# A change to a kernel

A Trainium2 kernel in raw Bass. Each change is traced through the code before it is run; then its result is given, and at the end why.

## The inputs

From the reference program:

~~~python
D_MODEL = 2048
BATCH = 1
SEQ = 256
DEPTH = 1
GRID_W = 64
D_MIX = D_MODEL
NH_A = 4
DH_A = D_MIX // 2 // NH_A
W_A = NH_A * DH_A
NH_B = 8
DH_B = (D_MIX - W_A) // NH_B
W_B = NH_B * DH_B
CHUNK = 64
WIN_ROWS_MAX = 8
WIN_COLS = 16
D_FF = ((8 * D_MODEL // 3 + 255) // 256) * 256
CONV_W = 3
N_MOD = 6
N_GATES = 4 * NH_A
IN_SIZES = (W_A, W_A, W_A, W_A, N_GATES, W_B, W_B, W_B)
IN_COLS = sum(IN_SIZES)
IN_SPLITS = tuple(int(s) for s in np.cumsum(IN_SIZES)[:-1])
EPS = 1e-6
HEAD_DIM = 64
A_Q_HEADS = 16
A_KV_HEADS = 4
A_GROUP = A_Q_HEADS // A_KV_HEADS
WINDOW = 128
B_HEADS = 16
BLOCK = 128
D_FF_2 = ((8 * D_MODEL // 3 + 255) // 256) * 256
A_Q_W = A_Q_HEADS * HEAD_DIM
A_KV_W = A_KV_HEADS * HEAD_DIM
B_W = B_HEADS * HEAD_DIM
IN_SPLITS_2 = (A_Q_W, A_KV_W, A_KV_W, B_W, B_W, B_W, D_MODEL, D_MODEL)
IN_WIDTH = sum(IN_SPLITS_2)
IN_OFFSETS = tuple(int(o) for o in np.cumsum(IN_SPLITS_2)[:-1])
_drawn_inputs = setup_inputs
def setup_inputs(seed=0):
    out = dict(first_inputs(seed))
    for name, value in second_inputs(seed + 1).items():
        if name != "x":
            out[name + "_2"] = value
    return out
def setup_inputs(seed=0):
    import zlib
    import numpy as np
    out = dict(_drawn_inputs(seed))
    spreads = {}
    factors = {'g_norm1': 7.778,
     'g_head_a': 8.0,
     'rpb': 8.0,
     'g_norm2': 7.418,
     'conv_b': 8.0,
     'norm_mix_g_2': 5.243,
     'sink_logits_2': 20.412,
     'norm_ffn_g_2': 4.088,
     'norm_final_g_2': 7.626}
    for name, (base, spread) in spreads.items():
        noise = np.random.default_rng([zlib.crc32(name.encode()), seed]).standard_normal(out[name].shape)
        drawn = base * np.exp(spread * noise) if base else spread * noise
        out[name] = __import__('jax').numpy.asarray(drawn.astype(out[name].dtype))
    for name, factor in factors.items():
        out[name] = (out[name] * factor).astype(out[name].dtype)
    return out
~~~

## The kernel

This version passes the check below. Parts that the changes do not touch are left out, as marked.

~~~python
from contextlib import ExitStack
import concourse.bass as bass
from concourse import mybir
F32 = mybir.dt.float32
F32R = mybir.dt.float32r
I32 = mybir.dt.int32
ALU = mybir.AluOpType
ACT = mybir.ActivationFunctionType
AX_X = mybir.AxisListType.X
P = 128
S = 256
ST = S // P
CW = 512
KB = 2
RING = 4
# ... lines 16 to 21 stand in the diff
        self.kts = w.shape[0] // P
        self.nb = self.kts // KB
        self.chunks, self.block0, self.chunk0 = chunks, block0, chunk0
        self.col0, self.col_e, self.col_i, self.rot = col0, col_e, col_i, rot
        assert (2 * self.nb) % RING == 0 and block0 % RING == 0
    def block(self, i, e, j):
        return self.block0 + e * self.nb + j + i * (2 * self.nb)
    def kt(self, j):
        return (j + self.rot) % self.nb * KB
    def slot(self, e, j):
# ... lines 32 to 36 left out
    def chunk(self, i, e):
        return self.chunk0 + e + i * 2
    def bank(self, e):
        return (self.chunk0 + e) % 2
    def col(self, i, e):
        return self.col0 + e * self.col_e + i * self.col_i
def walk(eng, chunks, step, cut=0):
    step(0, 0, True)
    pairs = (chunks - 1) // 2
# ... lines 46 to 52 stand in the diff
                step(i + 1, 0, False, True)
        with eng.Fori(cut, pairs) as i:
            step(i, 1, False)
            step(i + 1, 0, False)
    if chunks % 2 == 0:
        step((chunks - 1) // 2, 1, False)
def walk_unrolled(eng, chunks, step):
    for c in range(chunks):
        step(c // 2, c % 2, c == 0)
def two_blocks(nc, x, c, w_ada, b_ada, g_norm1, w_in, b_gates, g_head_a, rpb, w_out, g_norm2, w_up,
               conv_w, conv_b, w_down, g_final, norm_mix_g_2, w_in_2, sink_logits_2, w_branch_a_2,
               w_branch_b_2, w_out_2, norm_ffn_g_2, w_ffn_in_2, w_ffn_down_2, norm_final_g_2, out):
    D = x.shape[2]
    DT = D // P
    F = w_down.shape[1]
    FT = F // P
    HA = b_gates.shape[1] // 4
    DA = g_head_a.shape[1] // HA
    WA = HA * DA
    HB = rpb.shape[1]
    RR, RC = rpb.shape[2], rpb.shape[3]
    GW = 64
    GR = S // GW
    WC = 16
    DB = WA // HB
    HS, HK, DH = 16, 4, 64
    NJ = GR + 2
    w_ada, w_in, w_out, w_up, w_down = w_ada[0], w_in[0], w_out[0], w_up[0], w_down[0]
# ... lines 81 to 84 left out
    gemms = []
    def gemm(w, chunks, col0=0, col_e=CW, col_i=2 * CW, rot=0):
# ... lines 87 to 91 left out
    g_in_a = gemm(w_in, 3 * WA // CW)
    g_in_b = gemm(w_in, 3 * WA // CW, col0=GATES0 + 4 * HA)
    g_in_o = gemm(w_in, WA // CW, col0=3 * WA)
    g_out = gemm(w_out, D // CW, rot=WA // P // KB)
    g_up = gemm(w_up, 2 * F // CW, col_e=F, col_i=CW)
    g_down = gemm(w_down, D // CW)
    N_QKV2 = HS * DH + 2 * HK * DH + 3 * HS * DH
    g_in2a = gemm(w_in_2, N_QKV2 // CW)
    g_in2b = gemm(w_in_2, 2 * D // CW, col0=N_QKV2)
    g_bra = gemm(w_branch_a_2, D // CW)
    g_brb = gemm(w_branch_b_2, D // CW)
    g_out2 = gemm(w_out_2, D // CW)
    g_up2 = gemm(w_ffn_in_2, 2 * F // CW, col_e=F, col_i=CW)
    g_down2 = gemm(w_ffn_down_2, D // CW)
    ctx = ExitStack()
    def sb(name, shape, dt=F32, scope=ctx):
        return scope.enter_context(nc.sbuf_tensor(name, shape, dt))
# ... lines 109 to 114 stand in the diff
        xres = sb("xres", [P, ST, D])
        h_hi = sb("h_hi", [P, DT, S], F32R)
        h_lo = sb("h_lo", [P, DT, S], F32R)
        gate2 = sb("gate2", [P, D])
        ident = sb("ident", [P, P])
# ... lines 120 to 132 stand in the diff
        wg_hi = sb("wg_hi", [P, DT, P], F32R, scope=s0)
        wg_lo = sb("wg_lo", [P, DT, P], F32R, scope=s0)
        s0.close()
        s1 = ExitStack()
        proj = sb("proj", [P, ST, 7 * WA], scope=s1)
# ... lines 138 to 144 stand in the diff
        flip = sb("flip", [P, P], scope=s1)
# ... lines 146 to 153 stand in the diff
        vrows = proj[0:104, 1, 1536:1536 + 3 * P].rearrange("p (a b) -> p a b", a=3)
        wg = proj[:, 1, 2048:2048 + DT * 4 * HA].rearrange("p (t n) -> p t n", t=DT)
        def gate_columns(w):
            return w[:, :, :].rearrange("p t (y h) -> p t y h", y=4)[:, :, :, 0:HA]
        accf = acc.rearrange("p a b -> p (a b)")
# ... lines 159 to 166 left out
        na_bias = gate2[:, 0:4 * NJ * GW].rearrange(
            "p (b j c) -> p b j c", b=4, j=NJ)
        xt1 = proj[:, :, QB0 + WA:QB0 + 2 * WA].rearrange("p t (b n) -> p b t n", b=2)
# ... lines 170 to 173 left out
        a_hi = sb("a_hi", [P, FT, S], F32R, scope=s2)
        a_lo = sb("a_lo", [P, FT, S], F32R, scope=s2)
        ff = sb("ff", [P, 2, ST, CW], scope=s2)
        hf_ff = ff[:, 0].rearrange("p b (a s) -> p b a s", a=2)
        g4 = ff[:, 1].rearrange("p t (a s) -> p (t a) s", a=2)
        s2.close()
# ... lines 180 to 186 stand in the diff
        m_hi = sb("m_hi", [P, DT, S], F32R, scope=s4)
        m_lo = sb("m_lo", [P, DT, S], F32R, scope=s4)
        s4.close()
        gp = [ctx.enter_context(nc.psum_tensor(f"gp{i}", [P, ST, CW], F32)) for i in range(2)]
        tp = ctx.enter_context(nc.psum_tensor("tp", [P, 4, CW], F32))
        raw_landed = [sem(f"raw_landed{i}") for i in range(RING)]
        hi_ready = sem("hi_ready")
        lo_ready = sem("lo_ready")
# ... lines 195 to 201 stand in the diff
        mod_rows = sem("mod_rows")
        mod_ready = sem("mod_ready")
        x_landed = [sem(f"x_landed{i}") for i in range(ST)]
        vec_landed = sem("vec_landed")
# ... lines 206 to 217 left out
        x_final = sem("x_final")
# ... lines 219 to 228 left out
        dve_chain = sem("dve_chain")
# ... lines 230 to 238 left out
        ml_s = sem("ml_s")
# ... lines 240 to 249 left out
        na_bias_landed = [sem(f"na_bias_landed{i}") for i in range(4)]
# ... lines 251 to 253 left out
        na_s = sem("na_s")
# ... lines 255 to 271 left out
        gain_landed = sem("gain_landed")
        gain_used = sem("gain_used")
        sink_landed = sem("sink_landed")
# ... lines 275 to 279 left out
        sw_max = sem("sw_max")
# ... lines 281 to 292 left out
        sk_suf = sem("sk_suf")
        sk_arg = sem("sk_arg")
        sk_exp = sem("sk_exp")
        sk_a = sem("sk_a")
# ... lines 297 to 303 left out
        PART2 = 4 * DT
        PART2B = PART2 + 6 * 12
        PART2C = PART2B + 2 * 4
        K1 = DT - 4
# ... lines 308 to 313 stand in the diff
        LAG = RING - 1
        SW0 = 7
        SK0 = SW0 + HS + 5
        SK1 = SK0 + 9
        SK_END = SK1 + HS + 5
        assert SK_END + LAG <= g_in2b.chunks * g_in2b.nb
# ... lines 320 to 332 left out
        SW = carve(7424, 64).rearrange("p (b a n) -> p b a n", b=2, a=4)
# ... lines 334 to 357 left out
        def _(sp):
            def load(g, i, e, j):
                b = g.block(i, e, j)
                if not isinstance(b, int) or b >= RING:
                    sp.wait_ge(lo_ready, b - (RING - 1))
# ... lines 363 to 373 stand in the diff
            sp.dma_start(xres[:, 0, :], x[0, 0:P, :]).then_inc(x_landed[0], 16)
            sp.dma_start(xres[:, 1, :], x[0, P:S, :]).then_inc(x_landed[1], 16)
            for k in range(2):
                for p in range(4):
                    sp.dma_start(ada_first[:, 4 * k + p, :],
                                 w_ada[k * P:(k + 1) * P, p * ADA_W:(p + 1) * ADA_W]
                                 ).then_inc(ada1_landed[4 * k + p], 16)
            prime(g_in_a)
            with sp.Fori(1, DT // 2) as i:
                for k in range(2):
                    for p in range(4):
                        sp.wait_ge(ada_summed, i * 8 + (4 * k + p - 7))
# ... lines 386 to 468 stand in the diff
                sp.dma_start(out[0, t * P:(t + 1) * P, q * (D // 2):(q + 1) * (D // 2)],
                             xres[:, t, q * (D // 2):(q + 1) * (D // 2)]).then_inc(out_landed, 16)
            sp.wait_ge(out_landed, 16 * 2 * ST)
        @block.gpsimd
        def _(pool):
# ... lines 474 to 481 left out
            pool.dma_start(accf[0:1, :], b_ada[0:1, 0:2 * D]).then_inc(acc_bias[0], 16)
# ... lines 483 to 485 left out
            with nc.allow_non_contiguous_dma(reason="gate columns"):
                pool.dma_start(wg, w_in.rearrange("(t p) n -> p t n", p=P)[:, :, GATES0:GATES0 + 4 * HA]
                               ).then_inc(wg_landed, 16)
                pool.dma_start(bg[:, :], b_gates[0].rearrange("(y h) -> h y", h=HA)).then_inc(wg_landed, 16)
# ... lines 490 to 500 left out
                                    base=0, pattern=[[-1, P]], channel_multiplier=1
                                    ).then_inc(const_ready, 1)
            link(nc.gpsimd.memset(ga1, 0.0))
            pool.dma_start(ga1[0:1, :], b_ada[0:1, 2 * D:3 * D]).then_inc(acc_bias[1], 16)
# ... lines 505 to 511 stand in the diff
                    pred(v[:, :, 0:GW - WC], ALU.is_ge, NEG, WC // 2 - (GW - 1), [[0, NJ], [1, GW - WC]], 1)
                    right = v[:, :, WC:GW]
# ... lines 514 to 531 stand in the diff
                nd = ND[:, a:a + n]
                link(nc.gpsimd.iota(NDI[:, a:a + n].bitcast(I32), [[1, n]], base=base, channel_multiplier=-1))
                link(nc.gpsimd.tensor_copy(nd, NDI[:, a:a + n].bitcast(I32)))
                pred(nd, ALU.is_ge, NEG, -base, [[-1, n]], 1)
# ... lines 536 to 547 left out
            for h in range(HS):
                pool.wait_ge(sk_exp, h + 1)
                av = AA[:, h % 2].rearrange("p (a b) -> p a b", a=3)[:, 0:3:2, :]
                nc.gpsimd.tensor_tensor(av, av, M2, ALU.mult).then_inc(sk_a, 1)
            def step_b(i, e, first):
                for t in range(ST):
                    pool.wait_ge(drained[t], g_brb.chunk(i, e) + 1)
                    m = gates2[:, t, bass.ds(g_brb.col(i, e), CW)]
# ... lines 556 to 561 stand in the diff
            def split(g, i, e, j):
                b, s = g.block(i, e, j), g.slot(e, j)
                act.wait_ge(raw_landed[s], 16 * (g.turn(i, e, j) + 1))
                if not isinstance(b, int) or b >= RING:
# ... lines 566 to 570 left out
            def stream(g, drain, side=None, each=None, nxt=None, tail=None, unrolled=False):
                def step(i, e, first):
                    for j in range(g.nb):
                        if not (first and j < RING):
                            split(g, i, e, j)
                        if j == RING - 1 and not first:
                            drain(i if e else i - 1, 1 - e)
                        if each:
                            each(i, e, j, first)
                    if side and not first and e == 0:
                        side(i - 1)
                (walk_unrolled if unrolled else walk)(act, g.chunks, step)
                if nxt:
                    prime(nxt, range(RING - 1 if tail else RING))
                if tail:
                    chunk_done(g, (g.chunks - 1) // 2, (g.chunks - 1) % 2)
                    tail()
                    prime(nxt, (RING - 1,))
                drain((g.chunks - 1) // 2, (g.chunks - 1) % 2)
            def chunk_done(g, i, e):
                act.wait_ge(block_used, g.done(i, e))
            def drain_proj(g, dst, col0):
                def drain(i, e):
                    chunk_done(g, i, e)
                    nc.scalar.copy(dst[:, 0, bass.ds(col0 + i * 2 * CW + e * CW, CW)], gp[g.bank(e)][:, 0, :]
                                   ).then_inc(drained[0], 1)
                return drain
            def square(n, c, x_ready):
                for t in range(ST):
# ... lines 600 to 605 left out
                    nc.scalar.activation(junk[:, :], xres[:, t, c * CW:(c + 1) * CW], ACT.Square,
                                         accum_out=ssq[:, t, c:c + 1]).then_inc(sq_ready, 1)
            def root(n):
                act.wait_ge(ms_ready, n + 1)
                nc.scalar.activation(stat[:, 4:6], stat[:, 2:4], ACT.Sqrt).then_inc(rms_ready, 1)
            def added(g, c, done0):
                return lambda t: act.wait_ge(x_final, done0 + ST * c + t + 1)
            def drained_to(g, c):
                return lambda t: act.wait_ge(drained[t], g.chunk0 + c + 1)
            def high(full0, base, src):
                for kp in range(NP8):
                    act.wait_ge(h_full, full0 + kp + 1)
                    nc.scalar.copy(h_hi[:, 2 * kp:2 * kp + 2, :], src[:, kp % 2]).then_inc(h_high, 1)
            def high_direct(base, kps, dst, scale=None):
                for kp in kps:
                    act.wait_ge(xt_ready, base + kp + 1)
                    src = tp[:, kp % 4, :].rearrange("p (a s) -> p a s", a=2)
# ... lines 623 to 630 left out
            def rows(tile, r, vec, landed=vec_landed):
                n = vec.shape[0] // P
                act.dma_start(vrows[r:r + n, tile, :], vec.rearrange("(t p) -> t p", p=P)
                               ).then_inc(landed, 16)
# ... lines 635 to 667 left out
            def mlstm(k):
# ... lines 669 to 684 left out
                if part == 2:
                    act.wait_ge(ml_arg, h + 1)
                    act.wait_ge(gc_ready, 1)
                    for a, n, t, q in ((0, 256, 0, 0), (256, 128, 1, 0), (384, 128, 0, 2), (512, 256, 1, 2)):
                        nc.scalar.activation(ml_e[:, a:a + n], ml_e[:, a:a + n], ACT.Exp,
                                             bias=gcol[:, t, q, h:h + 1]).then_inc(ml_exp, 1)
# ... lines 691 to 703 left out
            def neighbours(k):
# ... lines 705 to 710 left out
                if 0 <= n < HB:
# ... lines 712 to 714 left out
                    for t in range(ST):
                        nc.scalar.activation(na_sc[:, n % 2, t], tp[:, 1, t * S:(t + 1) * S], ACT.Exp,
                                             bias=nst[:, n % 2, 0, t:t + 1],
# ... lines 718 to 784 left out
            def early(n, base, x_ready, scale):
                def each(i, e, j, first):
                    c_ = 2 * i + e - 1
                    if j == 7 and not first:
                        square(n, c_, x_ready(c_))
                        high_direct(base, (2 * c_, 2 * c_ + 1), h_hi, scale)
                return each
# ... lines 792 to 822 left out
            def mixers(k):
# ... lines 824 to 828 left out
                if SW0 <= k < SK0:
                    h = k - SW0
                    if h < HS:
# ... lines 832 to 834 left out
                        for t, (a, n) in enumerate(((0, P), (P, S))):
                            nc.scalar.activation(SC[:, h % 2, a:a + n], SC[:, h % 2, a:a + n], ACT.Exp,
                                                 bias=SW[:, h % 2, 1, t:t + 1],
                                                 accum_out=SW[:, h % 2, 2, t:t + 1])
                        nc.scalar.activation(SW[:, h % 2, 3, 0:2], SW[:, h % 2, 1, 0:2], ACT.Exp,
                                             bias=sink[:, h:h + 1]).then_inc(sw_exp, 1)
# ... lines 841 to 850 left out
                if SK0 <= k < SK0 + 8:
                    n = k - SK0
                    act.wait_ge(q2_t, 6 + n + 1)
                    src = tp[:, n % 4, :].rearrange("p (a s) -> p a s", a=2)
# ... lines 855 to 929 left out
            xs = xres[:, 1, 0:D // 2]
            nc.scalar.activation(xs, xs, ACT.Identity, scale=rstd[:, 5, 1:2]).then_inc(half_out[2], 1)
        @block.tensor
        def _(pe):
            mm = nc.tensor.matmul
            def stream(g, hi, lo, kt0, ready, side=None, each=None, unrolled=False):
                def step(i, e, first):
                    if not (first and g.chunk0 < 2):
                        for t in range(ST):
                            pe.wait_ge(drained[t], g.chunk(i, e) - 1)
                    for j in range(g.nb):
                        pe.wait_ge(lo_ready, g.block(i, e, j) + 1)
                        if first:
                            ready(j)
                        s = g.slot(e, j)
                        for k in range(KB):
                            kt, n = g.kt(j) + k, j * KB + k
                            for t in range(ST):
                                ps = slice(t * P, (t + 1) * P)
                                o = gp[g.bank(e)][:, t, :]
                                mm(o, hi[:, kt0 + kt, ps], w_hi[:, s, k, :], start=n == 0, stop=False)
                                mm(o, hi[:, kt0 + kt, ps], w_lo[:, s, k, :], start=False, stop=False)
                                last = mm(o, lo[:, kt0 + kt, ps], w_hi[:, s, k, :], start=False,
                                          stop=n == g.kts - 1)
                        last.then_inc(block_used, 1)
                        if side and e == 0 and not first and j == 2:
                            side(i - 1)
                        if each:
                            each(i, e, j, first)
                (walk_unrolled if unrolled else walk)(pe, g.chunks, step)
# ... lines 960 to 1077 left out
            def neighbours(k):
                n = k
                if 0 <= n < HB:
# ... lines 1081 to 1087 left out
                    for q in range(2):
                        for t in range(ST):
                            col = QB0 + q * WA + n * DB
# ... lines 1091 to 1116 left out
                if 0 <= n < HB:
# ... lines 1118 to 1120 left out
                    for kk in range(ST):
                        col = QB0 + 2 * WA + n * DB
# ... lines 1123 to 1157 left out
            def early(base, x_ready):
                def each(i, e, j, first):
                    c_ = 2 * i + e - 1
                    if j == 3 and not first:
                        transpose_in(base, (2 * c_, 2 * c_ + 1), xres, 0, x_ready(c_))
                return each
# ... lines 1164 to 1190 left out
            def mixers(k):
                if k < 6:
# ... lines 1193 to 1200 left out
                    for a in range(2):
                        for t in range(ST):
                            src = (proj2[:, t, QA2 + (2 * n + a) * P:QA2 + (2 * n + a + 1) * P] if n < 4 else
# ... lines 1204 to 1232 left out
                if SK0 <= k < SK0 + 8:
# ... lines 1234 to 1238 left out
                    col = (QS2 if n < 4 else KS2) + 2 * (n % 4) * P
# ... lines 1240 to 1293 left out
        def _(dve):
# ... lines 1295 to 1304 left out
            def stream(g, drain, side=None, each=None, before=None, nxt=None, tail=None, early=None,
                       unrolled=False):
                def step(i, e, first, extra=False):
                    for j in range(g.nb):
                        if before:
                            before(i, e, j, first)
                        if not (first and j < RING):
                            split(g, i, e, j)
                        if j == RING - 1 and not first:
                            drain(i if e else i - 1, 1 - e)
                        if each:
                            each(i, e, j, first)
                        if early and (first or extra):
                            early(i, e, j, first)
                    if side and not first and e == 0:
                        side(i - 1)
                if unrolled:
                    walk_unrolled(dve, g.chunks, step)
                else:
                    walk(dve, g.chunks, step, CUT if early else 0)
                if nxt:
                    prime(nxt, range(RING - 1 if tail else RING))
                if tail:
                    tail()
                    prime(nxt, (RING - 1,))
                drain((g.chunks - 1) // 2, (g.chunks - 1) % 2)
# ... lines 1331 to 1369 left out
            def low_direct(base, kps, hi, lo, scale=None):
                for kp in kps:
                    dve.wait_ge(h_high, base + kp + 1)
                    src = tp[:, kp % 4, :].rearrange("p (a s) -> p a s", a=2)
# ... lines 1374 to 1386 left out
            def add_ada(a, ring, k, dst):
                V.scalar_tensor_tensor(dst, ring, c_act[:, bass.ds(k, 1)], dst, ALU.mult, ALU.add
                                       ).then_inc(ada_summed, 1)
            dve.wait_ge(silu_ready, 1)
            dve.wait_ge(acc_bias[0], 16)
            def ada_part1(i, k2, peeled):
                for p in range(4):
                    dve.wait_ge(ada1_landed[4 * k2 + p], i * 16 + 16)
                    if not (peeled and k2 == 0):
                        dve.wait_ge(ada_summed, i * 8 + (4 * k2 + p - 3))
# ... lines 1397 to 1417 left out
            V.memset(stat[:, 8:9], 0.0).then_inc(mod_ready, 1)
            handover(0, HB_NORM0, hf, mod[:, 1, :], mod[:, 0, :])
            def ada2(k0):
                def each(i, e, j, first):
                    if first and k0 == 0:
                        if j in (2, 3):
                            return
                        j -= 2 if j > 3 else 0
# ... lines 1426 to 1432 stand in the diff
                        if j == 2:
# ... lines 1434 to 1440 stand in the diff
                def hook(i, e, j, first):
                    k = (2 * i + e) * g.nb + j - LAG
                    if k >= 0:
                        part(k)
# ... lines 1445 to 1447 left out
            def mlstm_before(k):
# ... lines 1449 to 1457 left out
                if k >= ML0 and h < HA and part == 2:
                    dve.wait_ge(ml_s, h + 1)
# ... lines 1460 to 1466 left out
            def mlstm_after(k):
# ... lines 1468 to 1474 left out
                if k == 2:
# ... lines 1476 to 1478 left out
                    V.tensor_tensor(fg, ga_t[:, 0:2, :], ga_t[:, 2:4, :], ALU.add).then_inc(gm_ready, 1)
# ... lines 1480 to 1504 left out
                if k == ML0 + HA * ML_H:
                    dve.wait_ge(ml_sq, 2 * HA)
# ... lines 1507 to 1512 left out
            stream(g_in_b, drain_proj(g_in_b, proj, QB0), each=in_b_each, before=at(g_in_b, mlstm_before),
                   nxt=g_in_o, unrolled=True)
            def neighbours_before(k):
                n = k - 1
                if 0 <= n < HB:
                    dve.wait_ge(na_s, n + 1)
# ... lines 1519 to 1529 left out
            def na_low():
                for kp in range(4):
                    sl = slice(HB + 2 * kp, HB + 2 * kp + 2)
                    dve.wait_ge(na_hi, kp + 1)
                    V.tensor_tensor(h_lo[:, sl, :].rearrange("p a (t s) -> p a t s", t=2), na_out(kp),
                                    h_hi[:, sl, :].bitcast(F32).rearrange("p a (t s) -> p a t s", t=2),
# ... lines 1536 to 1546 stand in the diff
            dve.wait_ge(ml_rms, 1)
            link(V.reciprocal(hcol[:, 2, :], hcol[:, 2, :]))
            for t in range(ST):
                dve.wait_ge(ml_rms, 2 + t)
                for h in range(HA):
                    ht = proj[:, t, h * DA:(h + 1) * DA]
                    last = V.scalar_tensor_tensor(ht, ht, hcol[:, 2, 2 * h + t:2 * h + t + 1],
# ... lines 1554 to 1556 left out
            def drain_gated(g, gate, buf, done0):
                def drain(i, e):
                    chunk_done(g, i, e)
                    c_ = 2 * i + e
                    if c_ >= 2:
                        dve.wait_ge(x_final, done0 + 2 * (c_ - 1))
                    for t in range(ST):
                        V.tensor_tensor(buf[:, e, t, :], gp[g.bank(e)][:, t, :], gate[:, bass.ds(g.col(i, e), CW)],
                                        ALU.mult).then_inc(drained[t], 1)
                return drain
            def spread(dst, b0):
                for b in range(2):
                    V.tensor_copy(dst[:, b * 2 * CW:(b + 1) * 2 * CW],
                                  tp[:, 2 * b:2 * b + 2, :].rearrange("p t n -> p (t n)")).then_inc(mod_ready, 1)
                dve.wait_ge(mod_ready, b0 + 2)
            def out_each(i, e, j, first):
                c_ = 2 * i + e
                if first and j == 4:
# ... lines 1575 to 1583 stand in the diff
                if c_ == 3 and j == 7:
                    dve.wait_ge(mod_sum, 4)
                    V.tensor_copy(srow[:, :], tp[0:2 * DT, 3, 0:P]).then_inc(mod_rows, 1)
            stream(g_out, drain_gated(g_out, ga1, xt1, 0), each=out_each, nxt=g_up)
            dve.wait_ge(mod_sum, 5)
            mod_columns(1, "g2")
            V.memset(stat[:, 9:10], 0.0).then_inc(mod_ready, 1)
# ... lines 1591 to 1593 left out
            def drain_g(i, e):
                if e == 1:
                    chunk_done(g_up, i, e)
                    for t in range(ST):
                        dve.wait_ge(drained[t], g_up.chunk(i, e))
                        V.tensor_copy(ff[:, 1, t, :], gp[g_up.bank(e)][:, t, :]).then_inc(drained[t], 1)
            gt = tp[:, 2:4, :].rearrange("p b (a s) -> p (b a) s", a=2)
            ut = tp[:, 0:2, :].rearrange("p b (a s) -> p (b a) s", a=2)
            def conv(i, half):
                def col(tile, r, f):
                    return vcol[:, tile, bass.ds(i * 4 + (r + f), 1)]
# ... lines 1605 to 1609 left out
                for f in fs:
                    dve.wait_ge(ff_conv, i * 12 + (n0 + f % 2 + 1))
                    V.scalar_tensor_tensor(g4[:, f, 1:S], gt[:, f, 0:S - 1], col(1, 0, f), g4[:, f, 1:S],
                                           ALU.mult, ALU.add).then_inc(ff_conv, 1)
                for f in fs:
                    dve.wait_ge(ff_conv, i * 12 + (n0 + f % 2 + 3))
                    V.scalar_tensor_tensor(g4[:, f, 0:S - 1], gt[:, f, 1:S], col(2, 0, f), g4[:, f, 0:S - 1],
                                           ALU.mult, ALU.add).then_inc(ff_conv, 1)
# ... lines 1618 to 1627 left out
            def glu_parts(i):
                dve.wait_ge(ff_hi, i + 1)
                V.tensor_tensor(a_lo[:, bass.ds(i * 4, 4), :], g4, a_hi[:, bass.ds(i * 4, 4), :].bitcast(F32),
                                ALU.subtract).then_inc(ff_lo, 1)
                dve.wait_ge(ff_lo, i + 1)
            def ada3(i, e, j, first):
                if first:
                    n = 4
# ... lines 1636 to 1645 stand in the diff
                        dve.wait_ge(acc_bias[2], 16)
                    else:
                        dve.wait_ge(ada_summed, a - 1)
                    add_ada(a, ada_ring[:, j % 2, :], k, gate2[:, (j % 2) * ADA_W:(j % 2 + 1) * ADA_W])
            stream(g_up, drain_g, each=conv_each, early=ada3, nxt=g_down)
            gain2 = vcol[:, 0, VC["gfin"]:VC["gfin"] + DT]
            gain3 = vcol[:, 0, VC["ffng"]:VC["ffng"] + DT]
            def early(base, scale):
                def each(i, e, j, first):
                    c_ = 2 * i + e - 1
                    if j == 7 and not first:
                        low_direct(base, (2 * c_, 2 * c_ + 1), h_hi, h_lo, scale)
                return each
# ... lines 1659 to 1671 left out
            stream(g_down, drain_gated(g_down, gate2, ff, ST * g_out.chunks), each=down_each, nxt=g_in2a)
            low_direct(HB_NORM2, (6, 7), h_hi, h_lo, gain2)
            def between(i, e, j, first):
                if first:
                    if j == 4:
                        norm_stats(2)
                        dve.wait_ge(gain_landed, 16)
# ... lines 1679 to 1686 left out
            def scaled_drain(g, dst, rows):
                def drain(i, e):
# ... lines 1689 to 1691 left out
                    V.tensor_scalar(dst[:, 1, bass.ds(i * 2 * CW + e * CW, CW)], gp[g.bank(e)][:, 1, :],
                                    rows[:, 1:2], None, ALU.mult).then_inc(drained[1], 1)
                return drain
            stream(g_in2a, scaled_drain(g_in2a, proj2, rows2), each=between, nxt=g_in2b)
            ka = proj2[:, :, KA2:KA2 + HK * DH].rearrange("p t (g d) -> p t g d", g=HK)
            dve.wait_ge(drained[0], g_in2b.chunk0)
            dve.wait_ge(drained[1], g_in2b.chunk0)
# ... lines 1699 to 1701 left out
            last.then_inc(kdup_ready, 1)
            def mixers_before(k):
                if SW0 <= k < SK0:
# ... lines 1705 to 1710 stand in the diff
                            dve.wait_ge(sw_ptm, h - 1)
                        link(V.scalar_tensor_tensor(SC[:, h % 2], tp[:, h % 2, 0:SW_N], DH ** -0.5,
                                                    TB[:, h % 2], ALU.mult, ALU.add))
                        V.tensor_reduce(sw[:, 0, 0:1], SC[:, h % 2, 0:P], AX_X, ALU.max)
                        link(V.tensor_reduce(sw[:, 0, 1:2], SC[:, h % 2, P:SW_N], AX_X, ALU.max))
                        V.tensor_scalar(sw[:, 1, 0:2], sw[:, 0, 0:2], sink[:, h:h + 1], -1.0, ALU.max, ALU.mult
                                        ).then_inc(sw_max, 1)
                if SK1 <= k < SK_END:
                    h = k - SK1 - 2
                    if 0 <= h < HS:
                        dve.wait_ge(sk_suf, h + 1)
                        V.tensor_tensor(LB[:, h % 2], LB[:, h % 2], tp[:, 2, 0:SW_N], ALU.subtract
                                        ).then_inc(sk_arg, 1)
            def mixers_after(k):
# ... lines 1725 to 1735 left out
                if SK1 <= k < SK_END:
                    h = k - SK1
                    if h < HS:
# ... lines 1739 to 1743 left out
                        if h >= 2:
                            dve.wait_ge(sk_suf, h - 1)
# ... lines 1746 to 1757 left out
            stream(g_in2b, scaled_drain(g_in2b, gates2, rows2), each=at(g_in2b, mixers_after),
                   before=at(g_in2b, mixers_before), nxt=g_bra, tail=mixed_low, unrolled=True)
            def drain_branch(g, col0):
                def drain(i, e):
                    chunk_done(g, i, e)
                    for t in range(ST):
                        dve.wait_ge(sig_ready, i * 2 * ST + (ST * (g.chunk0 - g_bra.chunk0 + e) + t + 1))
                        gate = gates2[:, t, bass.ds(col0 + g.col(i, e), CW)]
                        V.tensor_tensor(gate, gp[g.bank(e)][:, t, :], gate, ALU.mult).then_inc(drained[t], 1)
                return drain
            stream(g_bra, drain_branch(g_bra, 0), nxt=g_brb)
            stream(g_brb, drain_branch(g_brb, D), nxt=g_out2)
            low_direct(HB_MERGE, range(NP8), m_hi, m_lo)
            def drain_add(g):
                def drain(i, e):
                    chunk_done(g, i, e)
                    for t in range(ST):
                        xs = xres[:, t, bass.ds(g.col(i, e), CW)]
                        V.tensor_tensor(xs, gp[g.bank(e)][:, t, :], xs, ALU.add).then_inc(drained[t], 1)
                return drain
            stream(g_out2, drain_add(g_out2), each=early(HB_NORM3, gain3), nxt=g_up2)
# ... lines 1779 to 1796 left out
            def gain(c_):
                for t in range(ST):
                    dve.wait_ge(sq_ready, 4 * ST * 5 + ST * c_ + t + 1)
                    xs = xres[:, t, c_ * CW:(c_ + 1) * CW]
# ... lines 1801 to 1813 left out
            for n in (0, 1, 3):
                xs = xres[:, n // 2, (n % 2) * (D // 2):(n % 2 + 1) * (D // 2)]
# ... lines 1816 to 1837 left out
~~~

## The check

Each version is built for the chip and then run in the instruction-level simulator with its race detector on. The run must end, and the outputs must be finite and agree with the reference within bounds. A version can fail by a data race, a semaphore race, a deadlock, NaN or inf, wrong values, a read of memory that it has not written, or a refusal by the build. The simulator fills memory that was never written with NaN and refuses most reads of bytes that still belong to an earlier tile.

## Change 1, to the kernel above

~~~diff
--- before.py
+++ after.py
@@ -16,6 +16,7 @@
 NEG = -1e30
 EPS = 1e-6
 ADA_W = 1024
+AR = 3
 class Gemm:
     def __init__(self, w, chunks, block0, chunk0, col0, col_e, col_i, rot):
         self.w = w.rearrange("(t p) n -> p t n", p=P)
@@ -46,7 +47,7 @@
     if pairs == 1:
         step(0, 1, False)
         step(1, 0, False)
-    else:
+    elif pairs:
         if cut:
             with eng.Fori(0, cut) as i:
                 step(i, 1, False, True)
@@ -109,6 +110,13 @@
     def sem(name):
         return ctx.enter_context(nc.semaphore(name))
     with ctx:
+        stat = sb("stat", [P, 16])
+        rstd = sb("rstd", [P, 6, ST])
+        rows2 = sb("rows2", [P, ST])
+        ssq = sb("ssq", [P, ST, 4])
+        c_act = sb("c_act", [P, DT])
+        hcol = sb("hcol", [P, 3, 8])
+        bg = sb("bg", [HA, 4])
         raw = sb("raw", [P, RING, KB, CW])
         w_hi = sb("w_hi", [P, RING, KB, CW], F32R)
         w_lo = sb("w_lo", [P, RING, KB, CW], F32R)
@@ -120,13 +128,9 @@
         ones = sb("ones", [P, P])
         diag = sb("diag", [P, ST, P])
         vcol = sb("vcol", [P, 3, 104])
-        stat = sb("stat", [P, 16])
-        rstd = sb("rstd", [P, 6, ST])
-        rows2 = sb("rows2", [P, ST])
-        ssq = sb("ssq", [P, ST, 4])
         junk = sb("junk", [P, CW])
         mod = sb("mod", [P, 4, DT])
-        c_act = sb("c_act", [P, DT])
+        sb("to_line", [P, 8])
         VC = {"c": 0, "g1": 16, "g2": 32, "mixg": 48, "ffng": 64, "ghead": 80, "gfin": 88}
         s0 = ExitStack()
         sb("before_wg", [P, 2 * 7 * WA - 2 * DT * P], scope=s0)
@@ -138,7 +142,7 @@
         ada_sum = sb("ada_sum", [P, 6, ADA_W], scope=s1)
         ga1 = ada_sum[:, 0:2, :].rearrange("p a b -> p (a b)")
         acc = ada_sum[:, 2:6, :]
-        ada_ring = sb("ada_ring", [P, 2, ADA_W], scope=s1)
+        ada_ring = sb("ada_ring", [P, AR, ADA_W], scope=s1)
         sel = sb("sel", [HA, HA, P], scope=s1)
         pick = sb("pick", [P, 4 * DT - 1], scope=s1)
         srow = sb("srow", [2 * DT, P], scope=s1)
@@ -146,8 +150,6 @@
         mask_f = sb("mask_f", [P, S], scope=s1)
         mask_b = sb("mask_b", [P, S], scope=s1)
         gcol = sb("gcol", [P, ST, 4, HA], scope=s1)
-        bg = sb("bg", [HA, 4], scope=s1)
-        hcol = sb("hcol", [P, 3, 8], scope=s1)
         nst = sb("nst", [P, 2, 3, 2], scope=s1)
         ada_first = proj[:, :, :].rearrange("p a b -> p (a b)")[:, 0:8 * ADA_W].rearrange(
             "p (s n) -> p s n", s=8)
@@ -180,7 +182,7 @@
         s3 = ExitStack()
         proj2 = sb("proj2", [P, ST, N_QKV2], scope=s3)
         gates2 = sb("gates2", [P, ST, 2 * D], scope=s3)
-        tmp = sb("tmp", [P, 7680], scope=s3)
+        tmp = sb("tmp", [P, 7488], scope=s3)
         sink = sb("sink", [P, HS], scope=s3)
         s3.close()
         s4 = ExitStack()
@@ -195,7 +197,7 @@
         block_used = sem("block_used")
         drained = [sem(f"drained{i}") for i in range(ST)]
         ada1_landed = [sem(f"ada1_landed{i}") for i in range(8)]
-        ada_landed = [sem(f"ada_landed{i}") for i in range(2)]
+        ada_landed = [sem(f"ada_landed{i}") for i in range(AR)]
         ada_summed = sem("ada_summed")
         acc_bias = [sem(f"acc_bias{i}") for i in range(4)]
         mod_sum = sem("mod_sum")
@@ -308,6 +310,13 @@
         CUT = DT // 2 - 1
         PART3 = PART2 + 6 * DT
         ADA_N = PART3 + 2 * DT
+        def ada_slot(a):
+            return (a - PART2) % AR if a < PART3 else (a - PART3) % 2
+        def ada_count(a):
+            if a < PART3:
+                return 16 * ((a - PART2) // AR + 1)
+            return 16 * ((PART3 - PART2) // AR + (a - PART3) // 2 + 1)
+        assert (PART3 - PART2) % AR == 0 and 6 % AR == 0
         NP8 = DT // 2
         HB_NORM0, HB_ML, HB_NORM1, HB_NORM2 = 0, NP8, NP8 + 4, 2 * NP8 + 4
         HB_MERGE, HB_NORM3 = 3 * NP8 + 4, 4 * NP8 + 4
@@ -363,11 +372,6 @@
                 s = g.slot(e, j)
                 sp.dma_start(raw[:, s], g.w[:, g.kt(j):g.kt(j) + KB, bass.ds(g.col(i, e), CW)]
                              ).then_inc(raw_landed[s], 16)
-            def ada(a, slot, k, col):
-                if not isinstance(a, int) or a >= PART2 + 2:
-                    sp.wait_ge(ada_summed, a - 1)
-                sp.dma_start(ada_ring[:, slot, :], w_ada[bass.ds(k * P, P), bass.ds(col, ADA_W)]
-                             ).then_inc(ada_landed[slot], 16)
             def prime(g):
                 for j in range(RING):
                     load(g, 0, 0, j)
@@ -386,83 +390,16 @@
                         sp.dma_start(ada_first[:, 4 * k + p, :],
                                      w_ada[bass.ds(i * 2 * P + k * P, P), p * ADA_W:(p + 1) * ADA_W]
                                      ).then_inc(ada1_landed[4 * k + p], 16)
-            def stream(g, side=None, nxt=None, early=None, unrolled=False):
-                def step(i, e, first, extra=False):
+            def stream(g, nxt=None):
+                def step(i, e, first):
                     for j in range(g.nb):
                         if not (first and j < RING):
                             load(g, i, e, j)
-                        if side:
-                            side(i, e, j)
-                        if early and (first or extra):
-                            early(i, e, j)
-                if unrolled:
-                    walk_unrolled(sp, g.chunks, step)
-                else:
-                    walk(sp, g.chunks, step, CUT if early else 0)
+                walk(sp, g.chunks, step)
                 if nxt:
                     prime(nxt)
-            def ada_in(k0):
-                def side(i, e, j):
-                    if k0 == 0 and isinstance(i, int) and i + e == 0:
-                        for m in (j,) if j < 2 else (2, 3, 4, 5) if j == 7 else ():
-                            ada(PART2 + m, m % 2, 0, 2 * D + m * ADA_W)
-                    elif j < 6:
-                        ada(i * 12 + (PART2 + 6 * (k0 + e) + j), j % 2, i * 2 + (k0 + e), 2 * D + j * ADA_W)
-                return side
-            def ada_out(i, e, j):
-                c_ = 2 * i + e
-                for m in ((j,) if j < 4 else ()) if c_ else {6: (0, 1), 7: (2, 3)}.get(j, ()):
-                    ada(PART2C + 4 * c_ + m, m % 2, K1 + c_, 2 * D + (m + 2) * ADA_W)
-            def ada_up(i, e, j):
-                if isinstance(i, int) and i + e == 0:
-                    for m in (j,) if j < 2 else (2, 3) if j == 7 else ():
-                        ada(PART3 + m, m % 2, m // 2, 5 * D + (m % 2) * ADA_W)
-                elif j < 2:
-                    ada(i * 4 + (PART3 + 2 + 2 * e + j), j, i * 2 + (e + 1), 5 * D + j * ADA_W)
-            def bias(n):
-                if n < 4:
-                    sp.wait_ge(ml_s, HA)
-                else:
-                    sp.wait_ge(na_s, n - 3)
-                for a in range(2):
-                    src = bass.AP(tensor=rpb.tensor, offset=rpb.offset + n * RR * RC
-                                  + (RR // 2 - 2 - a) * RC + RC // 2 - (GW - 1),
-                                  ap=[[1, GW], [RC, NJ], [1, GW]])
-                    sp.dma_start(na_bias[a * GW:(a + 1) * GW, n % 4], src
-                                 ).then_inc(na_bias_landed[n % 4], 16)
-            def biases(i, e, j):
-                k = (2 * i + e) * g_in_o.nb + j
-                if j < 4:
-                    n = 4 * e + j
-                    ada(PART2B + n, n % 2, K1 + n // 2, 2 * D + (n % 2) * ADA_W)
-                if k == 0:
-                    for n in range(4):
-                        bias(n)
-                if 6 <= k < 6 + HB - 4:
-                    bias(k - 2)
-            assert g_in_a.chunks == g_in_b.chunks == 6
-            stream(g_in_a, ada_in(0), g_in_b)
-            stream(g_in_b, ada_in(g_in_a.chunks), g_in_o)
-            stream(g_in_o, biases, g_out, unrolled=True)
-            stream(g_out, ada_out, g_up)
-            stream(g_up, None, g_down, early=ada_up)
-            stream(g_down, None, g_in2a)
-            sp.wait_ge(drained[1], g_down.chunk0 + g_down.chunks)
-            sp.dma_start(gate2[:, :], bass.AP(tensor=g_final.tensor, offset=g_final.offset,
-                                              ap=[[0, P], [1, D]])).then_inc(gain_landed, 16)
-            sp.wait_ge(x_final, 2 * (g_out.chunks + g_down.chunks))
-            sp.dma_start(sink[:, :], bass.AP(tensor=sink_logits_2.tensor, offset=sink_logits_2.offset,
-                                             ap=[[0, P], [1, HS]])).then_inc(sink_landed, 16)
-            stream(g_in2a, None, g_in2b)
-            stream(g_in2b, None, g_bra)
-            stream(g_bra, None, g_brb)
-            stream(g_brb, None, g_out2)
-            sp.wait_ge(sk_a, HS)
-            sp.wait_ge(sk_suf, HS)
-            sp.dma_start(gate2[:, :], bass.AP(tensor=norm_final_g_2.tensor, offset=norm_final_g_2.offset,
-                                              ap=[[0, P], [1, D]])).then_inc(gain_landed, 16)
-            stream(g_out2, None, g_up2)
-            stream(g_up2, None, g_down2)
+            for g, nxt in zip(gemms, gemms[1:]):
+                stream(g, nxt)
             stream(g_down2)
             for t, q in ((0, 0), (1, 0), (0, 1), (1, 1)):
                 sp.wait_ge(half_out[2 * t + q], 1)
@@ -505,7 +442,36 @@
             pool.wait_ge(mod_ready, 1)
             link(nc.gpsimd.memset(acc, 0.0))
             pool.dma_start(accf[0:1, :], b_ada[0:1, 3 * D:5 * D]).then_inc(acc_bias[3], 16)
-            for n in range(HB):
+            def ada(a, k, col):
+                if a >= PART3 + 2:
+                    pool.wait_ge(ada_summed, a - 1)
+                elif a >= PART3:
+                    pool.wait_ge(ada_summed, PART3)
+                elif a >= PART2 + AR:
+                    pool.wait_ge(ada_summed, a - AR + 1)
+                s = ada_slot(a)
+                pool.dma_start(ada_ring[:, s, :], w_ada[k * P:(k + 1) * P, col:col + ADA_W]
+                               ).then_inc(ada_landed[s], 16)
+            def ada_cols(k):
+                for j in range(6):
+                    ada(PART2 + 6 * k + j, k, 2 * D + j * ADA_W)
+            def ada_gate(n):
+                ada(PART2B + n, K1 + n // 2, 2 * D + (n % 2) * ADA_W)
+            def ada_mod(c_, ms):
+                for m in ms:
+                    ada(PART2C + 4 * c_ + m, K1 + c_, 2 * D + (m + 2) * ADA_W)
+            def bias(n):
+                if n < 4:
+                    pool.wait_ge(ml_s, HA)
+                else:
+                    pool.wait_ge(na_s, n - 3)
+                for a in range(2):
+                    src = bass.AP(tensor=rpb.tensor, offset=rpb.offset + n * RR * RC
+                                  + (RR // 2 - 2 - a) * RC + RC // 2 - (GW - 1),
+                                  ap=[[1, GW], [RC, NJ], [1, GW]])
+                    pool.dma_start(na_bias[a * GW:(a + 1) * GW, n % 4], src
+                                   ).then_inc(na_bias_landed[n % 4], 16)
+            def window(n):
                 pool.wait_ge(na_bias_landed[n % 4], 32 * (n // 4 + 1))
                 for a in range(2):
                     v = na_bias[a * GW:(a + 1) * GW, n % 4]
@@ -514,18 +480,56 @@
                     nc.gpsimd.affine_select(out=right, in_=right, compare_op=ALU.is_ge, fill=NEG,
                                             base=GW - 1 + WC // 2 - 1 - WC, pattern=[[0, NJ], [-1, GW - WC]],
                                             channel_multiplier=-1).then_inc(na_bias_ready, 1)
+            def add_x(g, buf, c_):
+                for t in range(ST):
+                    pool.wait_ge(drained[t], g.chunk0 + c_ + 1)
+                    xs = xres[:, t, c_ * CW:(c_ + 1) * CW]
+                    nc.gpsimd.tensor_tensor(xs, xs, buf[:, c_ % 2, t, :], ALU.add).then_inc(x_final, 1)
+            for k in range(K1 - 1):
+                ada_cols(k)
+            for n in range(4):
+                bias(n)
+            ada_cols(K1 - 1)
+            for n in range(3):
+                ada_gate(n)
+            for n in range(4):
+                window(n)
+            ada_gate(3)
+            bias(4)
+            ada_gate(4)
+            bias(5)
+            window(4)
+            ada_gate(5)
+            bias(6)
+            window(5)
+            bias(7)
+            ada_gate(6)
+            window(6)
+            window(7)
+            ada_gate(7)
             pool.wait_ge(na_s, HB)
             link(nc.gpsimd.memset(gate2[:, :], 0.0))
             pool.dma_start(gate2[0:1, :], b_ada[0:1, 5 * D:6 * D]).then_inc(acc_bias[2], 16)
-            def add_x(g, buf):
-                def step(i, e, first):
-                    for t in range(ST):
-                        pool.wait_ge(drained[t], g.chunk(i, e) + 1)
-                        xs = xres[:, t, bass.ds(g.col(i, e), CW)]
-                        nc.gpsimd.tensor_tensor(xs, xs, buf[:, e, t, :], ALU.add).then_inc(x_final, 1)
-                walk(pool, g.chunks, step)
-            add_x(g_out, xt1)
-            add_x(g_down, ff)
+            ada_mod(0, range(4))
+            ada_mod(1, range(4))
+            ada_mod(2, range(3))
+            add_x(g_out, xt1, 0)
+            ada_mod(2, (3,))
+            ada_mod(3, range(3))
+            add_x(g_out, xt1, 1)
+            ada_mod(3, (3,))
+            add_x(g_out, xt1, 2)
+            add_x(g_out, xt1, 3)
+            for k in range(DT):
+                for j in range(2):
+                    ada(PART3 + 2 * k + j, k, 5 * D + j * ADA_W)
+            for c_ in range(g_down.chunks):
+                add_x(g_down, ff, c_)
+            pool.wait_ge(drained[1], g_down.chunk0 + g_down.chunks)
+            pool.dma_start(gate2[:, :], bass.AP(tensor=g_final.tensor, offset=g_final.offset,
+                                                ap=[[0, P], [1, D]])).then_inc(gain_landed, 16)
+            pool.dma_start(sink[:, :], bass.AP(tensor=sink_logits_2.tensor, offset=sink_logits_2.offset,
+                                               ap=[[0, P], [1, HS]])).then_inc(sink_landed, 16)
             pool.wait_ge(gain_used, ST)
             for a, base in ((0, 0), (P, -P)):
                 n = P if a == 0 else S
@@ -556,6 +560,10 @@
                     nc.gpsimd.tensor_tensor(m, m, gates2[:, t, bass.ds(D + g_brb.col(i, e), CW)],
                                             ALU.add).then_inc(merged, 1)
             walk(pool, g_brb.chunks, step_b)
+            pool.wait_ge(sk_a, HS)
+            pool.wait_ge(sk_suf, HS)
+            pool.dma_start(gate2[:, :], bass.AP(tensor=norm_final_g_2.tensor, offset=norm_final_g_2.offset,
+                                                ap=[[0, P], [1, D]])).then_inc(gain_landed, 16)
         @block.scalar
         def _(act):
             link = chain(act_chain, act)
@@ -1426,7 +1434,8 @@
                     if j >= 6:
                         return
                     a = i * 12 + (PART2 + 6 * (k0 + e) + j)
-                    dve.wait_ge(ada_landed[j % 2], i * 96 + 16 * (3 * (k0 + e) + j // 2 + 1))
+                    a0 = PART2 + 6 * (k0 + e) + j
+                    dve.wait_ge(ada_landed[ada_slot(a0)], i * (12 // AR * 16) + ada_count(a0))
                     if first and k0 == 0:
                         if j == 0:
                             dve.wait_ge(acc_bias[1], 16)
@@ -1434,7 +1443,7 @@
                             dve.wait_ge(acc_bias[3], 16)
                     else:
                         dve.wait_ge(ada_summed, a - 5)
-                    add_ada(a, ada_ring[:, j % 2, :], i * 2 + (k0 + e), ada_sum[:, j, :])
+                    add_ada(a, ada_ring[:, ada_slot(a0), :], i * 2 + (k0 + e), ada_sum[:, j, :])
                 return each
             stream(g_in_a, drain_proj(g_in_a, proj, 0), each=ada2(0), nxt=g_in_b)
             def at(g, part):
@@ -1536,11 +1545,11 @@
                                     ALU.subtract).then_inc(na_lo, 1)
             na_after = at(g_in_o, neighbours_after)
             def in_o_each(i, e, j, first):
-                if j < 4:
-                    n = 4 * e + j
-                    dve.wait_ge(ada_landed[n % 2], 16 * (3 * K1 + n // 2 + 1))
+                if j % 2:
+                    n = (e * g_in_o.nb + j) // 2
+                    dve.wait_ge(ada_landed[ada_slot(PART2B + n)], ada_count(PART2B + n))
                     dve.wait_ge(ada_summed, PART2B + n - (1 if n >= 2 else 5))
-                    add_ada(None, ada_ring[:, n % 2, :], K1 + n // 2, ada_sum[:, n % 2, :])
+                    add_ada(None, ada_ring[:, ada_slot(PART2B + n), :], K1 + n // 2, ada_sum[:, n % 2, :])
                 na_after(i, e, j, first)
             stream(g_in_o, drain_proj(g_in_o, proj, 3 * WA), each=in_o_each,
                    before=at(g_in_o, neighbours_before), nxt=g_out, tail=na_low, unrolled=True)
@@ -1575,9 +1584,10 @@
                     low_direct(HB_ML, range(4), h_hi, h_lo, vcol[:, 0, VC["ghead"]:VC["ghead"] + 8])
                 m = j if c_ else j - 4
                 if 0 <= m < 4:
-                    dve.wait_ge(ada_landed[m % 2], 16 * (3 * K1 + 4 + 2 * c_ + m // 2 + 1))
+                    a = PART2C + 4 * c_ + m
+                    dve.wait_ge(ada_landed[ada_slot(a)], ada_count(a))
                     dve.wait_ge(ada_summed, PART2C + 4 * c_ + m - (3 if c_ else 11))
-                    add_ada(None, ada_ring[:, m % 2, :], K1 + c_, acc[:, m, :])
+                    add_ada(None, ada_ring[:, ada_slot(a), :], K1 + c_, acc[:, m, :])
                 if c_ == 1 and j == 1:
                     dve.wait_ge(mod_sum, 3)
                     spread(ga1, 1)
@@ -1636,10 +1646,11 @@
                     if j in (2, 3):
                         return
                     j -= 2 if j > 3 else 0
-                    a, k, landed = PART3 + j, j // 2, 16 * (3 * DT + j // 2 + 1)
+                    a, k, landed = PART3 + j, j // 2, ada_count(PART3 + j)
                 else:
                     n = 2
-                    a, k, landed = i * 4 + (PART3 + 2 + 2 * e + j), i * 2 + (e + 1), i * 32 + 16 * (3 * DT + e + 2)
+                    a, k, landed = (i * 4 + (PART3 + 2 + 2 * e + j), i * 2 + (e + 1),
+                                    i * 32 + ada_count(PART3 + 2 + 2 * e))
                 if j < n:
                     dve.wait_ge(ada_landed[j % 2], landed)
                     if first and j < 2:
@@ -1705,6 +1716,8 @@
                     h = k - SW0
                     if h < HS:
                         sw = SW[:, h % 2]
+                        if h == 0:
+                            dve.wait_ge(sink_landed, 16)
                         dve.wait_ge(sw_s, h + 1)
                         dve.wait_ge(sw_bias, h + 1)
                         if h >= 2:
~~~

### Trace

1. Hunks in order.
 - `AR = 3`. `walk` gets `elif pairs:`.
 - `stat`, `rstd`, `rows2`, `ssq`, `c_act`, `hcol`, `bg` move to the front of `ctx`; `to_line` is new. `ada_ring` goes from 2 to 3 slots, `tmp` from 7680 to 7488 floats, `ada_landed` to 3 semaphores. `ada_slot` and `ada_count` are added.
 - SP loses every ada, bias, gain and sink load and keeps only weight streaming.
 - Pool gains those loads and an unrolled `add_x`.
 - DVE gets new slots and counts in `ada2`, `in_o_each`, `out_each`, `ada3`, and a new `sink_landed` wait.

2. Space, in bytes per partition, each tensor rounded up to 32.
 - `ctx`: small tensors 64+64+32+32+64+96+32 = 384; raw, w_hi, w_lo 49152; xres, h_hi, h_lo, gate2 57344; ident, ones, diag, vcol, junk, mod, to_line 512+512+1024+1248+2048+256+32 = 5632. Sum 112512.
 - The Trainium skill's SBUF page leaves about 208 KiB, so about 100,300 remain.
 - s1: 57344+24576+12288+2048+256+512+512+1024+1024+128+64 = 99776.
 - s2: 90112+8192 = 98304.
 - s3: 36864+32768+29952+64 = 99648.
 - All fit, s1 by about 500. `SW = carve(7424, 64)` ends at 7488, exactly the new `tmp`; other carves are left out.

3. New aliases, as offsets from the scope base.
 - `ada_ring` is 81920–94208. Slots 0 and 1 lie under `a_lo` tiles 36–43, as before. Slot 2 (90112–94208) now lies under `ff[:,0]`, which is `hf_ff`. `sel`, `pick`, `srow`, `flip` and `mask_f` lie under `ff[:,1]`.
 - The last tenant of slot 2 is a=159 ((159-64)%3 = 2). DVE adds it in g_out chunk 3, j=3, after `ada_landed[2]`. The norm data put in `hf_ff` follows `mod_columns(1, "g2")`, later in DVE order.
 - `srow` is read by PE. DVE waits `mod_sum` 5 before g_up, and `ff[:,1]` is first written in `drain_g`.
 - The last ring read in g_up is at i=7; a_lo tile 36 is written at i=9, after the data landed and after DVE's own waits on `ff_conv`, whose increments come after that read.
 - `sink` (99584–99648) lies over `gcol`, whose printed reader is ACT's Exp in mlstm, far before the g_down drains that Pool has waited for. No overlap is left open by the printed lines.

4. Ring numbers: DT=16, K1=12, PART2=64, PART2B=136, PART2C=144, PART3=160.
 - Does a load overwrite an unread slot? Load a waits `ada_summed >= a-2`, so add a-3, the slot's last reader, is complete. a=64..66 have fresh slots, and Pool has waited `mod_ready` 1.
 - a=160 and 161 wait 160. a=162 waits 161, so add 160 is done.
 - One DMA per slot semaphore is in flight, so the skill's warning about two DMAs sharing one semaphore is met.
 - Counts: 96/3 = 32 loads per slot before PART3. In `ada2` one i trip is 12 loads, 4 per slot, 64 = `12 // AR * 16`; a=76 at i=1 has slot 0 and count 16*5 = 80, equal to 64+16. In `ada3`, i=1, e=0 is a=166: 32+16*34 = 576, and `ada_count(166)` = 16*36 = 576. The last, i=7, e=0, is 190 and 191. Slot 2 stops at 512 and is not waited on there.

5. Accumulator waits in `in_o_each`: g_in_o has two chunks of 8 steps; odd j gives n=0..3 and then 4..7. n=0 waits 131, so add 130 on column 0 is complete; n=1 waits 132; n>=2 waits 136+n-1, covering the add two before. In g_out, chunk 0 waits 133+m, covering add 132+m. These close.

6. SP walk: g_in_o formerly used the unrolled form. Now `walk` with chunks=2 gives step(0,0), pairs=0 skipped by `elif pairs`, then step(0,1). Without that line the code would reach `eng.Fori(cut, pairs)` with both 0; with it the order is identical. The list `gemms` must follow creation order; the append is left out, but `prime(nxt)` pairs match the old sequence if it does.

7. Can Pool's single program order deadlock in g_in_b? Pool issues a=64..129, then `bias(0)` waits `ml_s` 4, then a=130..135. DVE needs a=130 at chunk 5, j=0, step 40. So PE must reach head 3's scores with DVE stopped at step 40. ML0, ML_H and the PE lines are left out. What shows is `k == ML0 + HA * ML_H` with k = step-3 at most 44, and head 3's scores consumed a head length earlier, at part 2. With a head length of 8 that puts the wait at k=38 or less, while DVE at step 40 has done k=37 `before`. The margin is not provable, but a start only a few steps below the maximum removes the concern. This remains an open risk.

8. The same `bias` used to sit behind SP's g_in_o loads, which had implied more DVE progress. Is `ml_s` 4 alone enough for gate2's old contents? The views at the left-out lines decide. The wait names the scores as gate2's last reader; nothing printed puts `ml_e` there.

9. Pool order in g_in_o. Gates 0–2 wait up to 136, met when g_in_b's adds finish; then windows 0–3 are released.
 - gate 3 waits 137 (DVE step 1); bias 4 waits `na_s` 1; gate 4 waits 138 (step 3); bias 5 waits `na_s` 2; window 4 follows.
 - gate 5 waits 139 (DVE step 5) before window 5. DVE step 5 handles k=2, needing `na_s` 2 and gate 2's data, both available.
 - gate 6 waits 140, add 139 at DVE step 7, before window 6. Step 7 has k=4, n=3, needs `na_s` 4, and its split needs only ring blocks that PE has used. PE blocked at n=6 has passed those.
 - gate 7 comes after window 7 and waits add 140, step 9. No cycle in the visible waits.

10. g_out: loads 144–154 need adds up to 151, which is chunk 1, j=3. `add_x(0)` needs the drain at the same j, issued before that add. DVE chunk 2, j=3 needs 155, issued after add_x(0). 156–158 need adds up to 155; add_x(1) needs drain 1, at chunk 2, j=3. 159 needs add 156, at chunk 3, j=0. Drain 2 needs `x_final` 2 and drain 3 needs 4; both are supplied. PART3 loads need only g_up adds, and Pool has no other duty there. No cycle.

11. gate2 and sink. The first gain DMA follows `drained[1]` at the end of g_down, after `drain_gated`'s last read. The second follows `sk_a`, `sk_suf` and Pool's g_brb waits, stronger than before. `sink` no longer waits `x_final` on SP, but its bytes do not meet `ff` (end 98304). DVE's `dve.wait_ge(sink_landed, 16)` at h=0 guards its read, and ACT follows `sw_max`.

12. Legality: the moved loads are plain same-dtype DRAM to SBUF copies, which the skill's DMA page allows from the GpSimd queue. No PSUM operand is added on Pool.

13. Weighing: the counts, slots, space and visible wait graph all close. The riskiest new access is ring slot 2 and its reuse, closed by `pool.wait_ge(ada_summed, a - AR + 1)`. The residual risk is bias 0–3 before a=130 against the hidden mlstm timing (deadlock) and gate2's hidden tenants (race). The forecast is a pass.

Verdict before the run: it passes the check (chance of passing: 77 in 100).

### Result

The version passed the check. It also gave the right result on a Trainium2 chip.

## Why change 1 passed

A near version failed with a data race:

~~~text
RaceCondition: Single-core race (core 0)
READ(sink) without proper synchronization with prior op WRITE(sink) that updates sink_landed to 16, but this READ only waited on sink_landed >= 0. The prior op is SDMA packets on SWDGE queue 0 (qPoolDynamic) engines 0,1,2,3,4,5,6,7,8,9,10,11,12,13,14,15 (#151 on engine 0).
Prior Instruction I-2244 :  PL DMACopy out=[dt.float32@sink_set:[[16, 128], [1, 16]]] in=[dt.float32@in_sink_logits_2_dram_set:[[0, 128], [1, 16]]] queue=qPoolDynamic mode=Copy oob_is_err=True cce_op=AluOpType.bypass single_packet=False ant_dge_precooked=False  update:S[sink_landed]+=16
[cut]
~~~

From that version to this one:

~~~diff
--- before.py
+++ after.py
@@ -1717,4 +1717,6 @@
                     if h < HS:
                         sw = SW[:, h % 2]
+                        if h == 0:
+                            dve.wait_ge(sink_landed, 16)
                         dve.wait_ge(sw_s, h + 1)
                         dve.wait_ge(sw_bias, h + 1)
~~~

The easiest place to break was `sink`. Change 1 moves its load from the SP queue to Pool, right after the first `gain_landed` load, and nothing printed makes a reader wait for that landing except the added `if h == 0: dve.wait_ge(sink_landed, 16)`. It stands before DVE's first `V.tensor_scalar(..., sink[:, h:h + 1], ...)`. ACT's later `bias=sink[:, h:h + 1]` should follow through `sw_max`, though its wait is left out.

The near version lacks just those two lines. Its message names the Pool DMA I-2244, "update:S[sink_landed]+=16", and a READ(sink) that "only waited on sink_landed >= 0". The reader is cut off; it is likely that `tensor_scalar`. The rule comes from the message, and the DMA page agrees: only the full 16 says the data landed.

No left-out wait on `sink_landed` covers that read, since the near version would have kept it. The old kernel was therefore likely accepted because the load preceded SP's weight loads, whose `raw_landed` waits the readers follow. The DMA page says completion is not FIFO per issuing engine: a later k = 1 DMA's semaphore says nothing about an earlier k = 16 DMA's other 15 engines, so such a cover depends on the shapes of the loads, as a direct wait does not. Ring reuse before PART3 is held by `pool.wait_ge(ada_summed, a - AR + 1)`, and space by about 500 bytes in s1.

The trace in hindsight. The forecast was right. Step 11 decided it, by quoting the `sink_landed` wait; step 13 ranked ring slot 2 as riskier, while the near run shows the `sink` read failing. Recounted: s1 is 99776 against about 100,300, a=166 needs 576, slot 2 ends at 512, and gate 7 needs add 140. Step 1 is false where it says that SP loses every ada load and keeps only weight streaming: SP still loads `xres` and `ada_first` and stores `out`. Step 10 is loose where it says that the PART3 loads need only g_up adds, since a=160 and a=161 wait for add 159 in g_out. Neither slip changes the verdict. Step 7 guessed a head length of 8; steps 3, 6, 8 and 11 leaned on left-out lines (readers of `gcol`, the `gemms` order, tenants of gate2, ACT's wait). The pass settles, for the simulator, the doubt about `bias(0)` standing before a=130 and the one about gate2's tenants; the chip's right result agrees for the run made.

To carry over. When a DMA moves to another issuing queue, look for a direct wait on its own semaphore before the first read of its destination, because an order that came through other loads of the old queue is lost.
